# A change to a kernel

A Trainium2 kernel in Tile. Each change is traced through the code before it is run; then its result is given, and at the end why.

## The reference

~~~python
import numpy as np
def setup_inputs():
    batch, num_patches, dim = 32, 196, 768
    mask_ratio = 0.75
    num_masked = int(num_patches * mask_ratio)
    return {
        "pred": np.random.randn(batch, num_masked, dim).astype(np.float32),
        "target": np.random.randn(batch, num_masked, dim).astype(np.float32),
        "norm_pix_loss": True,
    }
def reference(pred: np.ndarray, target: np.ndarray, norm_pix_loss: bool) -> np.ndarray:
    if norm_pix_loss:
        mean = target.mean(axis=-1, keepdims=True)
        var = target.var(axis=-1, keepdims=True)
        target = (target - mean) / np.sqrt(var + 1e-6)
    loss = np.mean((pred - target) ** 2, axis=-1)
    return loss.mean(axis=-1).astype(np.float32)
import numpy as _np_drawn
_drawn = setup_inputs
def setup_inputs():
    _np_drawn.random.seed(312450)
    return _drawn()
~~~

## The kernel

This version passes the check below.

~~~python
from contextlib import ExitStack
import concourse.bass as bass
import concourse.tile as tile
from concourse import bass_utils, mybir
from concourse._compat import with_exitstack
F32 = mybir.dt.float32
BF16 = mybir.dt.bfloat16
ALU = mybir.AluOpType
ACTF = mybir.ActivationFunctionType
@with_exitstack
def kernel_body(
    ctx: ExitStack,
    tc: tile.TileContext,
    pred: bass.AP,
    target: bass.AP,
    norm_pix_loss: bool,
    out: bass.AP,
):
    nc = tc.nc
    pin = tc.keep_in_program_order
    B, N, D = pred.shape
    eps = 1e-6
    P = 128
    J = P // B
    KJ = (N + J - 1) // J
    KM = N - (J - 1) * KJ
    assert KJ == KM + 1
    RP = B * (J - 1)
    half = D // 2
    BANK = 512
    REST = KM
    pred_f = pred.rearrange("b n d -> (b n) d")
    targ_f = target.rearrange("b n d -> (b n) d")
    def rows_of(c):
        return RP if c == REST else P
    data = ctx.enter_context(tc.tile_pool(name="data", bufs=1))
    work = ctx.enter_context(tc.tile_pool(name="work", bufs=16))
    diffs = ctx.enter_context(tc.tile_pool(name="diffs", bufs=5))
    small = ctx.enter_context(tc.tile_pool(name="small", bufs=8))
    singles = ctx.enter_context(tc.tile_pool(name="singles", bufs=1))
    psum1 = ctx.enter_context(tc.tile_pool(name="psum1", bufs=1, space=bass.MemoryType.PSUM))
    stream = []
    def piece(kind, c0, c1, d0=0, d1=D, q="sw"):
        stream.append((kind, c0, c1, d0, d1, q))
    piece("t", 0, 4, q="hw")
    piece("t", REST, REST + 1, q="hw")
    piece("t", 4, 8)
    piece("t", 8, 12)
    piece("p", REST, REST + 1)
    piece("t", 12, 16)
    piece("t", 16, 24)
    piece("p", 0, 4)
    piece("t", 24, 32)
    piece("p", 4, 12)
    piece("t", 32, 36)
    for c in range(12, 24, 4):
        piece("p", c, c + 4)
    for c in range(24, 32, 2):
        piece("p", c, c + 2)
    for c in range(32, 35):
        piece("p", c, c + 1)
    piece("p", KM - 1, KM, 0, BANK)
    piece("p", KM - 1, KM, BANK, D)
    groups = [(0, 1), (2, 3), (REST,)] + [tuple(range(c, c + 4)) for c in range(4, KM, 4)]
    units = [((c, c + 1), 0, D, "ACT" if c < 16 else "DVE+ACT") for c in range(0, 24, 2)]
    units.insert(2, ((REST,), 0, D, "ACT"))
    units += [((24,), 0, D, "DVE"), ((25,), 0, D, "DVE+ACT")]
    for u in [(c, c + 1) for c in range(26, KM - 4, 2)] + [(c,) for c in range(KM - 4, KM - 1)]:
        units += [(u, 0, BANK, "ACT"), (u, BANK, D, "DVE")]
    units += [((KM - 1,), 0, BANK, "ACT"), ((KM - 1,), BANK, D, "DVE")]
    ops, by_name = [], {}
    def op(name, engine, dur, needs, fn, rank=0.0, early=0.0):
        by_name[name] = len(ops)
        ops.append((name, engine, dur, needs, fn, rank, early))
    tbuf, pbuf, sbuf, rs = {}, {}, {}, {}
    KIND = {"t": tbuf, "p": pbuf}
    def load(kind, c0, c1, d0, d1, q):
        x = targ_f if kind == "t" else pred_f
        n, w = rows_of(c0), d1 - d0
        til = data.tile([P, (c1 - c0) * w], BF16 if q == "sw" else F32, name=f"{kind}{c0}_{d0}")
        src = bass.AP(tensor=x.tensor, offset=x.offset + c0 * D + d0,
                      ap=[[N * D, B], [KJ * D, J - 1 if c0 == REST else J], [1, (c1 - c0) * w]])
        eng = {"hw": nc.sync, "hw2": nc.scalar, "sw": nc.gpsimd}[q]
        pin(eng.dma_start(out=til[:n], in_=src))
        for c in range(c0, c1):
            KIND[kind].setdefault(c, []).append((d0, d1, til, (c - c0) * w))
    land, lanes, clock = {}, {"hw": [], "hw2": [], "sw": []}, 2.3
    for i, (kind, c0, c1, d0, d1, q) in enumerate(stream):
        w = (c1 - c0) * (d1 - d0)
        clock += w * rows_of(c0) / P * 0.915 / D + (0.0 if w >= 4 * D else 0.04)
        lanes[q].append(clock + 1.1)
        for c in range(c0, c1):
            land[kind, c, d0] = clock + 1.1
        k = len(lanes[q])
        op(("load", i), {"hw": "SP", "hw2": "ACT", "sw": "POOL"}[q], 0.6, [], lambda a=stream[i]: load(*a), rank=-1.0,
           early=0.0 if k <= 8 else lanes[q][k - 9] + 0.3)
    def landed(kind, c):
        return max(t for (k, cc, d), t in land.items() if k == kind and cc == c)
    ident = singles.tile([P, P], BF16)
    nident = singles.tile([P, P], BF16)
    mask = singles.tile([P, B], F32)
    mask_rest = singles.tile([P, B], F32)
    eps_t = singles.tile([P, 1], F32)
    def identities():
        for til, v in ((ident, 1.0), (nident, -1.0)):
            pin(nc.gpsimd.memset(til, 0.0))
            pin(nc.gpsimd.affine_select(out=til, in_=til, compare_op=ALU.not_equal, fill=v,
                                        base=0, pattern=[[-1, P]], channel_multiplier=1))
    def masks():
        for m, per, n in ((mask, J, P), (mask_rest, J - 1, RP)):
            pin(nc.gpsimd.memset(m, 1.0 / (N * D)))
            pin(nc.gpsimd.affine_select(out=m[:n], in_=m[:n], compare_op=ALU.is_ge, fill=0.0,
                                        base=0, pattern=[[-per, B]], channel_multiplier=1))
            pin(nc.gpsimd.affine_select(out=m[:n], in_=m[:n], compare_op=ALU.is_ge, fill=0.0,
                                        base=per - 1, pattern=[[per, B]], channel_multiplier=-1))
    op("eps", "DVE", 0.1, [], lambda: pin(nc.vector.memset(eps_t, eps)))
    op("ident", "POOL", 1.3, [], identities, rank=-2.0)
    op("masks", "POOL", 1.3, [], masks, rank=-2.0)
    mvs = {}
    def bn(out, parts):
        n = parts[0].shape[0]
        st = small.tile([P, len(parts), 6], F32, name="st")
        for j, x in enumerate(parts):
            pin(nc.vector.bn_stats(out=st[:n, j, :], in_=x))
        pin(nc.vector.bn_aggr(out=out, in_=st[:n, :len(parts)]))
    def stats(g, i):
        n, K = rows_of(g[0]), len(g)
        if i == 0:
            mvs[g] = small.tile([P, K, 2], F32, name="mv")
        if not norm_pix_loss:
            return
        (_, _, til, o), = tbuf[g[i]]
        bn(mvs[g][:n, i], [til[:n, o + a:o + a + half] for a in (0, half)])
    def root(g):
        n, K = rows_of(g[0]), len(g)
        r = small.tile([P, K], F32, name="r")
        nm = small.tile([P, K], F32, name="nm")
        for i, c in enumerate(g):
            rs[c] = (r[:n, i:i + 1], nm[:n, i:i + 1])
        rs[g] = r
        if not norm_pix_loss:
            pin(nc.vector.memset(r, 1.0))
            pin(nc.vector.memset(nm, 0.0))
            return
        mv = mvs[g]
        pin(nc.scalar.activation(out=r[:n], in_=mv[:n, :, 1], func=ACTF.Sqrt, bias=eps_t[:n], scale=1.0))
        pin(nc.scalar.activation(out=nm[:n], in_=mv[:n, :, 0], func=ACTF.Copy, scale=-1.0))
    def recip(g):
        n = rows_of(g[0])
        if norm_pix_loss:
            pin(nc.vector.reciprocal(out=rs[g][:n], in_=rs[g][:n]))
    for k, g in enumerate(groups):
        for i, c in enumerate(g):
            op(("bn", c), "DVE", 1.26, [], lambda g=g, i=i: stats(g, i), rank=k - 50.0 if c < 36 or c == REST else -1.5, early=landed("t", c))
        op(("root", k), "ACT", 0.55, [("bn", c) for c in g], lambda g=g: root(g), rank=-1.0)
        op(("recip", k), "DVE", 0.2, [("root", k)], lambda g=g: recip(g), rank=-60.0)
    group_of = {c: k for k, g in enumerate(groups) for c in g}
    def normalise(u, c):
        n = rows_of(c)
        if c == u[0]:
            s = work.tile([P, 2 * D], BF16, name="s")
            for m, cc in enumerate(u):
                sbuf[cc] = (s, m * D)
        s, so = sbuf[c]
        (_, _, til, o), = tbuf[c]
        r, nm = rs[c]
        pin(nc.gpsimd.tensor_scalar(out=s[:n, so:so + D], in0=til[:n, o:o + D], scalar1=nm, scalar2=r,
                                    op0=ALU.add, op1=ALU.mult))
    zs = {}
    def pred_of(c, d0):
        x0, _, til, o = next(e for e in pbuf[c] if e[0] <= d0 < e[1])
        return til, o + d0 - x0
    def product(u, d0, w, src, so, eye, first):
        n, z = rows_of(u[0]), zs[u, d0]
        runs = [(0, so, w)] if w % D == 0 else [(k * BANK, so + k * D, w // len(u)) for k in range(len(u))]
        for zo, o, e in runs:
            for a in range(0, e, BANK):
                b = min(e, a + BANK)
                pin(nc.tensor.matmul(z[:n, zo + a:zo + b], eye[:n, :n], src[:n, o + a:o + b],
                                     start=first, stop=not first))
    def wide(u):
        return len(u) == 2 or u[0] == KM - 1
    def sub_target(u, d0, w):
        if u in pairs_pe:
            zs[u, d0] = pools["pairs"].tile([P, 3 * BANK], F32, name="z")
            pairs_pe.remove(u)
        else:
            if "parts" not in pools:
                pools["stack"].close()
                pools["parts"] = ctx.enter_context(tc.tile_pool(name="parts", bufs=2, space=bass.MemoryType.PSUM))
                pools["last"] = ctx.enter_context(tc.tile_pool(name="last", bufs=3, space=bass.MemoryType.PSUM))
            if wide(u):
                zs[u, d0] = pools["parts"].tile([P, 2 * BANK], F32, name="zp")
            else:
                zs[u, d0] = pools["last"].tile([P, BANK], F32, name="zl")
        s, so = sbuf[u[0]]
        product(u, d0, w, s, so + d0, nident, True)
    def add_pred(u, d0, w):
        product(u, d0, w, *pred_of(u[0], d0), ident, False)
    def square_act(u, d0, w, dest):
        n, z = rows_of(u[0]), zs[u, d0]
        pin(nc.scalar.activation(out=z[:n, :w], in_=z[:n, :w], func=ACTF.Square, accum_out=dest[:n]))
    def difference(u, d0, w):
        z = zs[u, d0] = diffs.tile([P, 2 * D], BF16, name="zd")
        s, so = sbuf[u[0]]
        til, o = pred_of(u[0], d0)
        K, e = len(u), w // len(u)
        if e == D:
            x, y, v = z[:, :w], til[:, o:o + w], s[:, so:so + w]
        elif K == 1:
            x, y, v = z[:, :w], til[:, o:o + w], s[:, so + d0:so + d0 + w]
        else:
            x = z[:, :w].rearrange("p (k d) -> p k d", d=e)
            y = til[:, o - d0:o - d0 + K * D].rearrange("p (k d) -> p k d", d=D)[:, :, d0:d0 + e]
            v = s[:, so:so + K * D].rearrange("p (k d) -> p k d", d=D)[:, :, d0:d0 + e]
        pin(nc.vector.tensor_tensor(out=x, in0=y, in1=v, op=ALU.subtract))
    def square_dve(u, d0, w, dest):
        z = zs[u, d0][:, :w]
        pin(nc.vector.scalar_tensor_tensor(out=z, in0=z, scalar=1.0, in1=z, op0=ALU.mult, op1=ALU.mult,
                                           accum_out=dest))
    tail = 6
    n_early = len(units) - 1 - tail
    rl = singles.tile([P, n_early], F32)
    rl_sum = singles.tile([P, 1], F32)
    pairs_pe = [u for u, d0, d1, eng in units if eng == "ACT" and (u[0] == REST or len(u) * (d1 - d0) > 2 * BANK)]
    n_pairs = len(pairs_pe)
    pools = {"stack": ExitStack()}
    pools["pairs"] = pools["stack"].enter_context(tc.tile_pool(name="psum", bufs=2, space=bass.MemoryType.PSUM))
    finals = []
    early_ops, users, dusers, dprev, pusers, lusers, seen = [], [], [], [], [], [], set()
    for k, (u, d0, d1, eng) in enumerate(units):
        w = len(u) * (d1 - d0)
        arrive = max(t for (kk, c, d), t in land.items() if kk == "p" and c in u and d < d1)
        norms = [("norm", c) for c in u]
        for c in u:
            if c not in seen:
                op(("norm", c), "POOL", 1.02, [("recip", group_of[c])], lambda u=u, c=c: normalise(u, c), rank=k)
                seen.add(c)
        if k < len(units) - tail:
            if u[0] == REST:
                dest = singles.tile([P, 1], F32, name="rl_rest")
                finals.append((("sq", k), dest, mask_rest, RP))
            else:
                dest = rl[:, len(early_ops):len(early_ops) + 1]
                early_ops.append(("sq", k))
        else:
            dest = singles.tile([P, 1], F32, name=f"rl{k}")
            finals.append((("sq", k), dest, mask, P))
        if eng in ("DVE", "DVE+ACT"):
            op(("diff", k), "DVE", 0.57 * w / D + 0.05, norms + dusers[-5:-4] + dprev[-1:], lambda u=u, d0=d0, w=w: difference(u, d0, w), rank=-2.0,
               early=arrive)
            dusers.append(("sq", k))
            dprev.append(("diff", k))
            if eng == "DVE":
                op(("sq", k), "DVE", 1.0 * w / D, [("diff", k)],
                   lambda u=u, d0=d0, w=w, dest=dest: square_dve(u, d0, w, dest), rank=-1.0)
            else:
                op(("sq", k), "ACT", 0.65 * w / D + 0.22, [("diff", k)],
                   lambda u=u, d0=d0, w=w, dest=dest: square_act(u, d0, w, dest), rank=k)
            continue
        op(("subt", k), "PE", 0.37 * w / D, norms + (users[-2:-1] if len(users) < n_pairs else users[n_pairs - 1:n_pairs] + (pusers[-2:-1] if wide(u) else lusers[-3:-2])) + ["ident"],
           lambda u=u, d0=d0, w=w: sub_target(u, d0, w), rank=k + 0.0)
        op(("pred", k), "PE", 0.37 * w / D, [("subt", k)], lambda u=u, d0=d0, w=w: add_pred(u, d0, w), rank=k,
           early=arrive)
        op(("sq", k), "ACT", 0.65 * w / D + 0.22, [("pred", k)],
           lambda u=u, d0=d0, w=w, dest=dest: square_act(u, d0, w, dest), rank=k)
        users.append(("sq", k))
        if len(users) > n_pairs:
            (pusers if wide(u) else lusers).append(("sq", k))
    acc = psum1.tile([1, B], F32)
    op("rl_sum", "DVE", 0.2, early_ops, lambda: pin(nc.vector.tensor_reduce(
        out=rl_sum, in_=rl, axis=mybir.AxisListType.X, op=ALU.add)), rank=3.0)
    finals.insert(0, ("rl_sum", rl_sum, mask, P))
    turn = []
    def final(vec, m, n):
        turn.append(n)
        pin(nc.tensor.matmul(acc, vec[:n], m[:n], start=len(turn) == 1, stop=len(turn) == len(finals)))
    for i, (need, vec, m, n) in enumerate(finals):
        op(("final", i), "PE", 0.2, [need, "masks"], lambda v=vec, m=m, n=n: final(v, m, n), rank=90.0,
           early=max(land.values()) + 0.4)
    HOP = 0.15
    free = {e: 0.0 for e in ("SP", "POOL", "DVE", "ACT", "PE")}
    free["ACT"] = 0.0
    end, left, order = {}, list(range(len(ops))), []
    while left:
        best = None
        for i in left:
            name, engine, dur, needs, fn, rank, early = ops[i]
            if any(x not in end for x in needs):
                continue
            t = max([free[engine], early] + [end[x] + (0.0 if ops[by_name[x]][1] == engine else HOP) for x in needs])
            key = (t - (1.0 if name[0] == "root" else 0.0), rank, i)
            if best is None or key < best[0]:
                best = (key, i, t)
        _, i, t = best
        name, engine, dur, needs, fn, rank, early = ops[i]
        free[engine] = end[name] = t + dur
        left.remove(i)
        order.append((t, name, engine))
        fn()
    ob = singles.tile([1, B], F32)
    pin(nc.vector.tensor_copy(out=ob, in_=acc))
    nc.sync.dma_start(out=out, in_=ob[0, :])
_INS = ['pred', 'target', 'norm_pix_loss']
_OUTS = [((32,), 'float32')]
_NUMBERS = {'norm_pix_loss': True}
def kernel(**inputs):
    import numpy as _np
    import concourse.bacc as _bacc
    import concourse.tile as _tile
    from concourse import mybir as _mybir
    from concourse.bass_utils import run_bass_kernel_spmd as _run
    nc = _bacc.Bacc("TRN2", target_bir_lowering=False, num_devices=1)
    arrays, args = {}, []
    for name in _INS:
        if name in _NUMBERS:
            args.append(_NUMBERS[name])
            continue
        a = _np.ascontiguousarray(inputs[name])
        if a.dtype.kind in "iu":
            a = a.astype(_np.int64)
        arrays[f"in_{name}_dram"] = a
        args.append(nc.dram_tensor(f"in_{name}_dram", a.shape, _mybir.dt.from_np(a.dtype), kind="ExternalInput").ap())
    for i, (shape, dtype) in enumerate(_OUTS):
        dt = _mybir.dt.from_np(_np.dtype(dtype))
        args.append(nc.dram_tensor(f"out_{i}_dram", shape, dt, kind="ExternalOutput").ap())
    with _tile.TileContext(nc) as tc:
        kernel_body(tc, *args)
    r = _run(nc, [arrays], core_ids=[0])
    got = tuple(r.results[0][f"out_{i}_dram"] for i in range(len(_OUTS)))
    return got[0]
~~~

## The check

Each version is built for the chip and then run in the instruction-level simulator with its race detector on. The run must end, and the outputs must be finite and agree with the reference within bounds. A version can fail by a data race, a semaphore race, a deadlock, NaN or inf, wrong values, a read of memory that it has not written, or a refusal by the build. The simulator fills memory that was never written with NaN and refuses most reads of bytes that still belong to an earlier tile. Tile gives a tile its slot at its first write; tiles of one tag take their slots in the order in which the code first writes them, while other ready work may be reordered; a deadlock over slots is found when the kernel is built.

## Change 1, to the kernel above

~~~diff
--- before.py
+++ after.py
@@ -39,6 +39,7 @@
     small = ctx.enter_context(tc.tile_pool(name="small", bufs=8))
     singles = ctx.enter_context(tc.tile_pool(name="singles", bufs=1))
     psum1 = ctx.enter_context(tc.tile_pool(name="psum1", bufs=1, space=bass.MemoryType.PSUM))
+    mean = 1.0 / (N * D)
     stream = []
     def piece(kind, c0, c1, d0=0, d1=D, q="sw"):
         stream.append((kind, c0, c1, d0, d1, q))
@@ -98,8 +99,8 @@
         return max(t for (k, cc, d), t in land.items() if k == kind and cc == c)
     ident = singles.tile([P, P], BF16)
     nident = singles.tile([P, P], BF16)
-    mask = singles.tile([P, B], F32)
-    mask_rest = singles.tile([P, B], F32)
+    mask_rest = singles.tile([P, P], F32)
+    flat = singles.tile([P, 32], F32)
     eps_t = singles.tile([P, 1], F32)
     def identities():
         for til, v in ((ident, 1.0), (nident, -1.0)):
@@ -107,12 +108,11 @@
             pin(nc.gpsimd.affine_select(out=til, in_=til, compare_op=ALU.not_equal, fill=v,
                                         base=0, pattern=[[-1, P]], channel_multiplier=1))
     def masks():
-        for m, per, n in ((mask, J, P), (mask_rest, J - 1, RP)):
-            pin(nc.gpsimd.memset(m, 1.0 / (N * D)))
-            pin(nc.gpsimd.affine_select(out=m[:n], in_=m[:n], compare_op=ALU.is_ge, fill=0.0,
-                                        base=0, pattern=[[-per, B]], channel_multiplier=1))
-            pin(nc.gpsimd.affine_select(out=m[:n], in_=m[:n], compare_op=ALU.is_ge, fill=0.0,
-                                        base=per - 1, pattern=[[per, B]], channel_multiplier=-1))
+        pin(nc.gpsimd.memset(mask_rest, 1.0))
+        for base, sign in ((0, -1), (J - 2, 1)):
+            pin(nc.gpsimd.affine_select(out=mask_rest[:RP], in_=mask_rest[:RP], compare_op=ALU.is_ge, fill=0.0,
+                                        base=base, pattern=[[sign * (J - 1), P]], channel_multiplier=-sign * J))
+        pin(nc.gpsimd.memset(flat, 0.0))
     op("eps", "DVE", 0.1, [], lambda: pin(nc.vector.memset(eps_t, eps)))
     op("ident", "POOL", 1.3, [], identities, rank=-2.0)
     op("masks", "POOL", 1.3, [], masks, rank=-2.0)
@@ -199,7 +199,8 @@
         product(u, d0, w, *pred_of(u[0], d0), ident, False)
     def square_act(u, d0, w, dest):
         n, z = rows_of(u[0]), zs[u, d0]
-        pin(nc.scalar.activation(out=z[:n, :w], in_=z[:n, :w], func=ACTF.Square, accum_out=dest[:n]))
+        pin(nc.scalar.activation(out=z[:n, :w], in_=z[:n, :w], func=ACTF.Square, scale=mean ** 0.5,
+                             accum_out=dest[:n]))
     def difference(u, d0, w):
         z = zs[u, d0] = diffs.tile([P, 2 * D], BF16, name="zd")
         s, so = sbuf[u[0]]
@@ -216,11 +217,11 @@
         pin(nc.vector.tensor_tensor(out=x, in0=y, in1=v, op=ALU.subtract))
     def square_dve(u, d0, w, dest):
         z = zs[u, d0][:, :w]
-        pin(nc.vector.scalar_tensor_tensor(out=z, in0=z, scalar=1.0, in1=z, op0=ALU.mult, op1=ALU.mult,
+        pin(nc.vector.scalar_tensor_tensor(out=z, in0=z, scalar=mean, in1=z, op0=ALU.mult, op1=ALU.mult,
                                            accum_out=dest))
     tail = 6
     n_early = len(units) - 1 - tail
-    rl = singles.tile([P, n_early], F32)
+    rl = singles.tile([P, n_early + 1], F32)
     rl_sum = singles.tile([P, 1], F32)
     pairs_pe = [u for u, d0, d1, eng in units if eng == "ACT" and (u[0] == REST or len(u) * (d1 - d0) > 2 * BANK)]
     n_pairs = len(pairs_pe)
@@ -239,13 +240,13 @@
         if k < len(units) - tail:
             if u[0] == REST:
                 dest = singles.tile([P, 1], F32, name="rl_rest")
-                finals.append((("sq", k), dest, mask_rest, RP))
+                rest = (("sq", k), dest)
             else:
                 dest = rl[:, len(early_ops):len(early_ops) + 1]
                 early_ops.append(("sq", k))
         else:
             dest = singles.tile([P, 1], F32, name=f"rl{k}")
-            finals.append((("sq", k), dest, mask, P))
+            finals.append((("sq", k), dest))
         if eng in ("DVE", "DVE+ACT"):
             op(("diff", k), "DVE", 0.57 * w / D + 0.05, norms + dusers[-5:-4] + dprev[-1:], lambda u=u, d0=d0, w=w: difference(u, d0, w), rank=-2.0,
                early=arrive)
@@ -267,17 +268,21 @@
         users.append(("sq", k))
         if len(users) > n_pairs:
             (pusers if wide(u) else lusers).append(("sq", k))
-    acc = psum1.tile([1, B], F32)
-    op("rl_sum", "DVE", 0.2, early_ops, lambda: pin(nc.vector.tensor_reduce(
+    acc = psum1.tile([P, 1], F32)
+    op("rest", "PE", 0.3, [rest[0], "masks"], lambda: pin(nc.tensor.matmul(
+        acc, mask_rest[:RP], rest[1][:RP], start=True, stop=True)), rank=90.0)
+    op("rest_sum", "DVE", 0.15, ["rest"], lambda: pin(nc.vector.tensor_copy(out=rl[:, n_early:], in_=acc)), rank=4.0,
+       early=landed("t", KM - 1) + 2.0)
+    op("rl_sum", "DVE", 0.2, early_ops + ["rest_sum"], lambda: pin(nc.vector.tensor_reduce(
         out=rl_sum, in_=rl, axis=mybir.AxisListType.X, op=ALU.add)), rank=3.0)
-    finals.insert(0, ("rl_sum", rl_sum, mask, P))
-    turn = []
-    def final(vec, m, n):
-        turn.append(n)
-        pin(nc.tensor.matmul(acc, vec[:n], m[:n], start=len(turn) == 1, stop=len(turn) == len(finals)))
-    for i, (need, vec, m, n) in enumerate(finals):
-        op(("final", i), "PE", 0.2, [need, "masks"], lambda v=vec, m=m, n=n: final(v, m, n), rank=90.0,
-           early=max(land.values()) + 0.4)
+    total = ["rl_sum", rl_sum]
+    def add(vec):
+        s = singles.tile([P, 1], F32, name="s_all")
+        pin(nc.gpsimd.tensor_tensor(out=s, in0=total[1], in1=vec, op=ALU.add))
+        total[1] = s
+    for i, (need, vec) in enumerate(finals[:-2]):
+        op(("add", i), "POOL", 0.2, [need, total[0]], lambda v=vec: add(v), rank=91.0)
+        total[0] = ("add", i)
     HOP = 0.15
     free = {e: 0.0 for e in ("SP", "POOL", "DVE", "ACT", "PE")}
     free["ACT"] = 0.0
@@ -298,9 +303,13 @@
         left.remove(i)
         order.append((t, name, engine))
         fn()
-    ob = singles.tile([1, B], F32)
-    pin(nc.vector.tensor_copy(out=ob, in_=acc))
-    nc.sync.dma_start(out=out, in_=ob[0, :])
+    pin(nc.vector.scalar_tensor_tensor(out=flat[:, 0:1], in0=finals[-2][1], scalar=total[1], in1=finals[-1][1],
+                                       op0=ALU.add, op1=ALU.add))
+    rows = singles.tile([P, 32], F32)
+    pin(nc.vector.transpose(rows, flat))
+    ob = singles.tile([P, 32 // J], F32)
+    pin(nc.vector.tensor_reduce(out=ob, in_=rows.rearrange("p (b j) -> p b j", j=J), axis=mybir.AxisListType.X, op=ALU.add))
+    nc.sync.dma_start(out=out.rearrange("(q b) -> q b", q=P // 32), in_=ob[::32])
 _INS = ['pred', 'target', 'norm_pix_loss']
 _OUTS = [((32,), 'float32')]
 _NUMBERS = {'norm_pix_loss': True}
~~~

### Trace

1. The hunks, in order.
   - `mean = 1.0 / (N * D)` is a new Python number.
   - The masks become `mask_rest` [128,128] and `flat` [128,32], both F32 in `singles`. Two selects and one zero memset on Pool fill them.
   - `square_act` gains `scale=mean ** 0.5`, and `square_dve` takes `scalar=mean`.
   - `rl` gains one column.
   - `rest` holds the partial of chunk 36, and `finals` entries shrink to pairs.
   - `acc` becomes [128,1] in `psum1`. New ops are `rest` (PE), `rest_sum` (DVE) and a chain of `add` ops on Pool, whose tiles are named `s_all`.
   - The epilogue becomes a DVE add, a 32x32 transpose, a reduce and a strided store.

2. Constants. B=32, N=147, D=768, J=4, KJ=37, KM=36, RP=96. N*D is 112896, whose root is 336. ScalarE computes `func(scale * in + bias)`, so Square with scale 1/336 yields x²/112896. The DVE form computes (z·mean)·z. Both paths scale exactly once, and the old factor in the masks is gone, so the two match.

3. Does `mask_rest` send each of the 96 rows to the right batch? The first select keeps 4q - 3i >= 0. The second keeps 2 + 3i - 4q >= 0. With q = 3b + j, 3i must lie in [12b+4j-2, 12b+4j].
   - j=0 gives i=4b.
   - j=1 gives i=4b+1.
   - j=2 gives i=4b+2.

   Checks: q=0 gives i=0, q=50 (b=16, j=2) gives i=66, and q=95 (b=31, j=2) gives i=126. Column 4b+3 is all zero. Rows 96 to 127 stay 1.0 but the matmul reads only `mask_rest[:RP]`. The mapping is right.

4. The matmul `acc, mask_rest[:RP], rest[1][:RP], start=True, stop=True` has K=96, M=128, N=1, all fp32. All 128 partitions of `acc` are written, so the full read in `rest_sum` sees no unwritten bytes. `rest[1]` is written over 96 rows by `accum_out=dest[:n]`, the rows that are read. `rest` is bound once, at unit index 2, before any `fn()` runs.

5. PSUM banks: `psum1` takes 1. The pair pool takes 2 x 3 = 6, and later `parts` 2 x 2 plus `last` 3 takes 7. The peak is 8 of 8, as [128,1] still pads to one bank. The copy of `acc` reads a bank no other matmul uses.

6. Columns of `rl`. The units are 12 pairs, REST, 2 singles, 6 halves of the pairs 26 to 31, 6 halves of chunks 32 to 34, and 2 for chunk 35: 29 in all. `n_early` = 29 - 1 - 6 = 22. Early units k=0..22 without REST number 22 and fill columns 0..21. `rl[:, n_early:]` is column 22, shape [128,1], written by `rest_sum`. `rl_sum` needs both, so the reduce reads 23 written columns.

7. `finals` now holds only the six tail partials `rl23` to `rl28`. `finals[:-2]` gives four `add` ops. Names: the first needs `"rl_sum"`, the next ones `("add", 0)`, `("add", 1)`, `("add", 2)`, so the bodies run in chain order and `total[1]` advances with them. Pool reads and writes SBUF only here, which is legal.

8. Slots for the chain. Each body runs `s = singles.tile([P, 1], F32, name="s_all")`, then `out=s, in0=total[1]`. Does each call get its own bytes? `singles` is opened with `bufs=1`. What selects the slot group when only `name` is given? The code settles it. `load` always assigns to `til`, with `name=f"{kind}{c0}_{d0}"` in a `bufs=1` pool, and several of those tiles are live together, so the name, not the variable, must be the group. `dest` with `name=f"rl{k}"` works the same way. Conversely `name="s"` is created more than 16 times against `bufs=16`, and `name="z"` rotates over two slots of three banks, so equal names do share. All four `s_all` tiles therefore share one slot.

9. The chain by hand.
   - add 0: s0 = rl_sum + rl23. The first write of s0 takes the only `s_all` slot.
   - add 1: s1 = s0 + rl24. The instruction reads s0 and is also the first write of s1. s1 needs the slot, which s0 holds until every accessor of s0 is done. The last accessor of s0 is add 1 itself. So add 1 waits for a release that depends on add 1.
   - add 2 and add 3 would repeat the pattern, and the final `scalar=total[1]` is never reached.

   Could reordering help? No: the reader of the old tile and the first writer of the new one are a single instruction. No later tile or other engine can free the slot. The cycle exists on every schedule and slot assignment at build meets it.

10. The epilogue, briefly. `flat` is zeroed whole, then column 0 is written. The 32x32 block transpose puts `flat[32q+i, 0]` at partition 32q, column i. The reduce over j gives 8 batches per block, and `ob[::32]` yields [4,8] against `out` as (4,8), so batch 8q+b lands right. Whether a DMA source may step 32 partitions in dim 0 is not ruled out by the Trainium skill, which says the DGE takes partitions from dim 0.

11. Space. Data tiles take 121344 bytes per partition, `work` 49152 and `diffs` 15360, together 185856. The small tiles and the new ones add a few KiB, well below about 208 KiB usable.

12. Weighing. Scaling, the chunk-36 mapping, column counts, banks and the output layout all hold. The one fault found is the `s_all` chain with one slot, where the second `add` needs its own source released before it can write. It is certain rather than schedule-dependent, and it arises before simulation. The forecast is a slot deadlock found when the kernel is built.

Verdict before the run: it deadlocks (chance of passing: 4 in 100).

### Result

The version deadlocked.

~~~text
DeadlockException: Deadlock detected!
Tile s_all_573 (needed by I-574, InstTensorTensor from kernel.py::281) is waiting for a slot of tag 's_all' (without tag= or offset=, a tile's tag is its name) of pool 'singles' (bufs=1); all of that tag's slots are held by s_all_570.
If the tiles on a line above must be live at the same time, raise bufs= for their tag or give some of them another tag.
  line 336, in kernel: with _tile.TileContext(nc) as tc:
~~~

## Trying a fix

Steps 8 and 9 found it: `s_all_573` is the output of the second add, I-574, and the one slot of tag `s_all` in `singles` is held by `s_all_570`, that add's own input. Each link of the chain needs a distinct name.

~~~diff
--- before.py
+++ after.py
@@ -277,10 +277,10 @@
         out=rl_sum, in_=rl, axis=mybir.AxisListType.X, op=ALU.add)), rank=3.0)
     total = ["rl_sum", rl_sum]
-    def add(vec):
-        s = singles.tile([P, 1], F32, name="s_all")
+    def add(vec, i):
+        s = singles.tile([P, 1], F32, name=f"s_all{i}")
         pin(nc.gpsimd.tensor_tensor(out=s, in0=total[1], in1=vec, op=ALU.add))
         total[1] = s
     for i, (need, vec) in enumerate(finals[:-2]):
-        op(("add", i), "POOL", 0.2, [need, total[0]], lambda v=vec: add(v), rank=91.0)
+        op(("add", i), "POOL", 0.2, [need, total[0]], lambda v=vec, i=i: add(v, i), rank=91.0)
         total[0] = ("add", i)
     HOP = 0.15
~~~

The four sums get tags `s_all0` to `s_all3`, one slot each, so no add waits for its own input. `i=i` binds the index before the scheduling loop reuses `i`. Three more [128,1] tiles fit easily in the space counted. The remaining risk is the epilogue: the 32x32 transpose, the rearranged tile and the store from `ob[::32]`. Its layout traces correctly, so a pass is likely. Chance of passing: 88 in 100.

The patched version passed the check.

The pass confirms that four tags end the deadlock and that this input's outputs agree; the patched version was not run on a chip. The patch cures the fault for the check, taking three more small slots and losing no part of the change. "Each link of the chain needs a distinct name" is too strong: distinct tags or more `bufs=` are remedies the message offers, and adding in place into `rl_sum` would need no new tile.

## Why change 1 failed

The deciding rule is that a tile gets its slot at its first write, under a tag equal to its name when none is given. The check's description gives the first half and the message the second. The slot stays held until the last use of its tile, and here that last use is the very add that waits for the slot. The starting kernel had no such chain: its partials were accumulated by matmuls into the single PSUM tile `acc`, so no instruction read one tile of a tag while first-writing the next.

On a chip. The build stops while the instructions are being ordered, so no program exists and nothing reaches a chip.

The trace in hindsight. The forecast before the first run, a slot deadlock at build, was right. Steps 8 and 9 decided it and hold. Step 8 inferred the name-as-tag rule from `name=f"{kind}{c0}_{d0}"` and the rotating `s` tiles; the message then stated it outright.

Step 1 counts one memset on Pool but leaves out `memset(mask_rest, 1.0)`, whose 1.0 step 3 relies on. Recounted: 29 units, `n_early` 22, six entries in `finals`, four adds, 22 `s` tiles against `bufs=16`, and 185856 bytes for data, `work` and `diffs`.

Step 10 left open the store from `ob[::32]`. The patched version keeps that store, the mask mapping and the scaling, so its pass settles them together for the check, though none was tested alone. The store has not been run on a chip.

To carry over. When a change adds a running accumulation that makes a new tile per step, count the slots of its tag: bufs= must cover all the tiles of that tag that one instruction needs at once. With bufs=1, an instruction that reads the previous tile of a tag and first-writes the next tile of the same tag can never get its slot.
